# A change to a kernel

A Trainium2 kernel in Tile. Each change is traced through the code before it is run; then its result is given, and at the end why.

## The inputs

From the reference program:

~~~python
D_MODEL = 1024
BATCH = 1
SEQ = 512
DEPTH = 1
DEC_BATCH = 1
DEC_SEQ = 2048
PAST_LEN = 128
D_MIX = D_MODEL
D_A = D_MIX // 2
N_HEADS_A = 4
HEAD_A = D_A // N_HEADS_A
CHUNK_A = 128
D_B = D_MIX - D_A
N_HEADS_B = 4
HEAD_V_B = D_B // N_HEADS_B
D_K_B = D_B // 2
HEAD_K_B = D_K_B // N_HEADS_B
GATE_RANK = 16
GATE_NORMALIZER = 16.0
CHUNK_B = 64
EPS = 1e-6
SPLITS = [D_A, D_A, D_A, D_K_B, D_K_B, D_B, D_B, GATE_RANK, GATE_RANK]
D_IN = sum(SPLITS)
kernel_name = "hybrid_gmlp_gla_bidir_encoder"
_first_inputs = setup_inputs
_narrow_inputs = setup_inputs
_drawn_inputs = setup_inputs
def setup_inputs(seed: int = 0) -> dict:
    key = jax.random.key(seed)
    ks = jax.random.split(key, 16)
    f32 = jnp.float32
    nrm = lambda k, shape, scale: jax.random.normal(k, shape, f32) * scale
    return {
        "x_prompt": nrm(ks[0], (BATCH, SEQ, D_MODEL), 1.0),
        "x_sample": nrm(ks[1], (DEC_BATCH, DEC_SEQ, D_MODEL), 1.0),
        "norm_pre": 1.0 + nrm(ks[2], (DEPTH, D_MODEL), 0.02),
        "w_in": nrm(ks[3], (DEPTH, D_MODEL, D_IN), D_MODEL ** -0.5),
        "w_sp": nrm(ks[4], (DEPTH, N_HEADS_A, CHUNK_A, CHUNK_A), 0.5 * CHUNK_A ** -0.5),
        "b_sp": 1.0 + nrm(ks[5], (DEPTH, N_HEADS_A, CHUNK_A), 0.02),
        "g_v_a": 1.0 + nrm(ks[6], (DEPTH, D_A), 0.02),
        "w_gk_fwd": nrm(ks[7], (DEPTH, GATE_RANK, D_K_B), GATE_RANK ** -0.5),
        "b_gk_fwd": nrm(ks[8], (DEPTH, D_K_B), 0.01),
        "w_gk_bwd": nrm(ks[9], (DEPTH, GATE_RANK, D_K_B), GATE_RANK ** -0.5),
        "b_gk_bwd": nrm(ks[10], (DEPTH, D_K_B), 0.01),
        "g_norm_b": 1.0 + nrm(ks[11], (DEPTH, HEAD_V_B), 0.02),
        "w_out": nrm(ks[12], (DEPTH, D_MIX, D_MODEL), D_MIX ** -0.5),
        "norm_post": 1.0 + nrm(ks[13], (DEPTH, D_MODEL), 0.02),
    }
def setup_inputs(seed=0):
    import zlib
    import numpy as np
    out = dict(_first_inputs(seed))
    spreads = {}
    factors = {'b_sp': 33.92,
     'g_v_a': 63.549,
     'b_gk_fwd': 29.659,
     'b_gk_bwd': 27.66,
     'g_norm_b': 19.428,
     'norm_post': 11.011}
    for name, (base, spread) in spreads.items():
        noise = np.random.default_rng([zlib.crc32(name.encode()), seed]).standard_normal(out[name].shape)
        drawn = base * np.exp(spread * noise) if base else spread * noise
        out[name] = __import__('jax').numpy.asarray(drawn.astype(out[name].dtype))
    for name, factor in factors.items():
        out[name] = (out[name] * factor).astype(out[name].dtype)
    return out
def setup_inputs(seed=0):
    out = dict(_narrow_inputs(seed))
    wider = {'b_sp': 5.27, 'g_v_a': 5.45, 'g_norm_b': 5.3, 'norm_post': 3.1}
    for name, times in wider.items():
        mean = out[name].mean()
        out[name] = (mean + times * (out[name] - mean)).astype(out[name].dtype)
    return out
def setup_inputs(seed=0):
    import zlib
    import numpy as np
    out = dict(_drawn_inputs(seed))
    spreads = {}
    factors = {}
    for name, (base, spread) in spreads.items():
        noise = np.random.default_rng([zlib.crc32(name.encode()), seed]).standard_normal(out[name].shape)
        drawn = base * np.exp(spread * noise) if base else spread * noise
        out[name] = __import__('jax').numpy.asarray(drawn.astype(out[name].dtype))
    for name, factor in factors.items():
        out[name] = (out[name] * factor).astype(out[name].dtype)
    return out
~~~

## The kernel

This version passes the check below.

~~~python
from contextlib import ExitStack
import concourse.bass as bass
import concourse.tile as tile
from concourse import bass_isa, mybir
from concourse._compat import with_exitstack
from concourse.masks import make_identity
F32 = mybir.dt.float32
F32R = mybir.dt.float32r
F16 = mybir.dt.float16
I32 = mybir.dt.int32
AF = mybir.ActivationFunctionType
ALU = mybir.AluOpType
AX = mybir.AxisListType
P = 128
D = 1024
KC = 8
BT = 512
NB = 5
H = 4
DK = 64
EPS = 1e-6
GN = 16.0
COL_U, COL_V, COL_Z, COL_Q, COL_VB, COL_ZB, COL_LR = 0, 512, 1024, 1536, 2048, 2560, 3072
XS = 1024.0
WS = 16384.0
VS = 512.0
@with_exitstack
def tile_hybrid_gmlp_gla(ctx: ExitStack, tc: tile.TileContext, x_prompt, x_sample, norm_pre, w_in,
                         w_sp, b_sp, g_v_a, w_gk_fwd, b_gk_fwd, w_gk_bwd, b_gk_bwd, g_norm_b,
                         w_out, norm_post, y_prompt, y_sample):
    nc = tc.nc
    PSUM = bass.MemoryType.PSUM
    cp = ctx.enter_context(tc.tile_pool(name="const", bufs=1))
    wp = ctx.enter_context(tc.tile_pool(name="wpool", bufs=6))
    hp = ctx.enter_context(tc.tile_pool(name="hpool", bufs=2))
    bp = ctx.enter_context(tc.tile_pool(name="big", bufs=3))
    xp = ctx.enter_context(tc.tile_pool(name="xpool", bufs=2))
    tp = ctx.enter_context(tc.tile_pool(name="temps", bufs=1))
    sp = ctx.enter_context(tc.tile_pool(name="small", bufs=3))
    dp = ctx.enter_context(tc.tile_pool(name="scratch", bufs=1, space=bass.MemoryType.DRAM))
    pj = ctx.enter_context(tc.tile_pool(name="ps_proj", bufs=2, space=PSUM))
    pt = ctx.enter_context(tc.tile_pool(name="ps_tr", bufs=2, space=PSUM))
    psx = ctx.enter_context(tc.tile_pool(name="ps_sc", bufs=1, space=PSUM))
    po = ctx.enter_context(tc.tile_pool(name="ps_out", bufs=2, space=PSUM))
    def xrows(t, n):
        if t < 512:
            return x_prompt[0, t:t + n, :]
        return x_sample[0, t - 512:t - 512 + n, :]
    def yrows(t, n):
        if t < 512:
            return y_prompt[0, t:t + n, :]
        return y_sample[0, t - 512:t - 512 + n, :]
    scr = [dp.tile([P, 4, 5, BT], F32, name=f"scr{b}", tag=f"scr{b}") for b in range(NB)]
    ident = cp.tile([P, P], F32, name="ident")
    make_identity(nc, ident)
    neghalf = cp.tile([P, 4], F32, name="neghalf")
    nc.vector.memset(neghalf, -0.5)
    npre = cp.tile([P, KC], F32, name="npre")
    nc.sync.dma_start(out=npre, in_=norm_pre[0].rearrange("(k p) -> p k", p=P))
    anp = cp.tile([P, KC], F32, name="anp")
    nc.scalar.activation(anp, npre, AF.Abs)
    ones1 = cp.tile([1, P], F32, name="ones1")
    nc.vector.memset(ones1, 1.0)
    early, mains, aux, late = [], [], [], []
    def step(tasks, rev=False):
        for g in list(reversed(tasks) if rev else tasks):
            if next(g, "end") == "end":
                tasks.remove(g)
    def slot(main=None, new=(), first=(), rev=False, bg=0):
        early.extend(first)
        aux.extend(new)
        step(mains)
        step(early)
        step(aux, rev)
        work(bg)
        if main is not None:
            mains.append(main)
            next(main)
        for f in late:
            f()
        late.clear()
    hT = [None] * NB
    def x_stats(xt, junk, name):
        ms = sp.tile([P, 1], F32, name=f"xms{name}", tag="xms")
        nc.scalar.activation(junk, xt, AF.Square, accum_out=ms)
        nc.vector.tensor_scalar(ms, ms, 1.0 / (D * XS * XS), EPS / (XS * XS), op0=ALU.mult, op1=ALU.add)
        nc.gpsimd.tensor_tensor(ms, ms, neghalf[:, 0:1], op=ALU.pow)
        return ms
    def g_xprep(b, i):
        xt = xp.tile([P, D], F32, name=f"x{b}_{i}", tag="x")
        nc.sync.dma_start(out=xt, in_=xrows(b * BT + i * P, P))
        yield
        xs = xp.tile([P, 2, D], F16, name=f"xs{b}_{i}", tag="x")
        ms = x_stats(xt, xs[:, 0, :], f"{b}_{i}")
        yield
        nc.scalar.activation(xs[:, 0, :], xt, AF.Copy, scale=ms)
        nc.vector.scalar_tensor_tensor(xs[:, 1, :], xt, ms, xs[:, 0, :], op0=ALU.mult, op1=ALU.subtract)
        yield
        if i == 0:
            hT[b] = hp.tile([P, KC, 2, BT], F16, name=f"hT{b}", tag="hT")
        for a in range(2):
            nc.sync.dma_start_transpose(out=hT[b][:, :, a, i * P:(i + 1) * P], in_=xs[:, a, :])
    def x0_transpose(i, xt):
        trs = []
        for j in range(2):
            tr = pt.tile([P, 4, P], F32, name=f"xtr{i}_{j}", tag="tr")
            for k in range(4):
                nc.tensor.transpose(tr[:, k, :], xt[:, (4 * j + k) * P:(4 * j + k + 1) * P], ident)
            trs.append(tr)
        return trs
    def x0_hi(i, trs):
        for j in range(2):
            nc.scalar.activation(hT[0][:, 4 * j:4 * j + 4, 0, i * P:(i + 1) * P], trs[j], AF.Copy)
    def x0_lo(i, trs, j):
        nc.vector.tensor_tensor(hT[0][:, 4 * j:4 * j + 4, 1, i * P:(i + 1) * P], trs[j],
                                hT[0][:, 4 * j:4 * j + 4, 0, i * P:(i + 1) * P], op=ALU.subtract)
    def pow2_below(m2, name):
        nc.vector.tensor_scalar(m2, m2, 1e-30, None, op0=ALU.max)
        e = sp.tile([m2.shape[0], 1], F32, name=f"e_{name}", tag=f"s_e{m2.shape[0]}", bufs=2)
        nc.vector.tensor_scalar(e.bitcast(I32), m2.bitcast(I32), 0x7F800000, None, op0=ALU.bitwise_and)
        return e
    def row_bound(mx, name):
        nc.vector.tensor_tensor(mx, mx, anp, op=ALU.mult)
        m1 = sp.tile([P, 1], F32, name=f"m1_{name}", tag="s_m1", bufs=2)
        nc.vector.tensor_reduce(m1, mx, axis=AX.X, op=ALU.max)
        return m1
    def all_max(m1, name):
        m2 = sp.tile([P, 1], F32, name=f"m2_{name}", tag="s_m2", bufs=2)
        nc.gpsimd.partition_all_reduce(m2, m1, channels=P, reduce_op=bass_isa.ReduceOp.max)
        return m2
    def scales(e, name):
        inv = sp.tile([P, 1], F32, name=f"inv_{name}", tag="s_inv", bufs=2)
        nc.vector.reciprocal(inv, e)
        nps = sp.tile([P, KC], F32, name=f"nps_{name}", tag="s_nps", bufs=3)
        nc.vector.tensor_scalar(nps, npre, inv, WS, op0=ALU.mult, op1=ALU.mult)
        ev = cp.tile([P, 1], F32, name=f"ev_{name}")
        nc.vector.tensor_scalar(ev, e, 1.0 / (XS * WS), None, op0=ALU.mult)
        return nps, ev
    w_rows = w_in[0].rearrange("(k p) c -> p k c", p=P)
    def split_k(hi, lo, r, s):
        nc.scalar.activation(hi, r, AF.Copy, scale=s)
        nc.vector.scalar_tensor_tensor(lo, r, s, hi, op0=ALU.mult, op1=ALU.subtract)
    raws, W, EV, EVH = {}, {}, {}, {}
    def wload(col, name, where):
        if where == "big8":
            raws[name] = []
            for j in range(2):
                r = bp.tile([P, 4, 512], F32, name=f"raw_{name}{j}", tag="big8")
                nc.sync.dma_start(out=r, in_=w_rows[:, 4 * j:4 * j + 4, col:col + 512])
                raws[name] += [r[:, k, :] for k in range(4)]
        else:
            pool, tag = (wp, "W") if where == "W" else (hp, "hT")
            r = pool.tile([P, KC, 512], F32, name=f"raw_{name}", tag=tag)
            for j in range(2):
                nc.sync.dma_start(out=r[:, 4 * j:4 * j + 4, :], in_=w_rows[:, 4 * j:4 * j + 4, col:col + 512])
            raws[name] = [r[:, k, :] for k in range(KC)]
    def g_wprep(name):
        mx = sp.tile([P, KC], F32, name=f"mx_{name}", tag="s_mx", bufs=2)
        junk = po.tile([P, 512], F32, name=f"absj_{name}", tag="ok")
        for k in range(0, KC, 2):
            nc.scalar.activation(junk, raws[name][k], AF.Abs, accum_out=mx[:, k:k + 1])
            nc.vector.tensor_reduce(mx[:, k + 1:k + 2], raws[name][k + 1], axis=AX.X, op=ALU.max,
                                    apply_absolute_value=True)
            yield
        m2 = all_max(row_bound(mx, name), name)
        yield
        nps, EV[name] = scales(pow2_below(m2, name), name)
        EVH[name] = cp.tile([P, 1], F32, name=f"evh_{name}")
        nc.vector.tensor_scalar(EVH[name], EV[name], DK ** -0.5 if name == "qk" else 0.5, None, op0=ALU.mult)
        w = wp.tile([P, KC, 2, 512], F16, name=f"w_{name}", tag="W")
        W[name] = w
        pool_k = () if name == "zb" else (2, 5)
        for k in pool_k:
            nc.gpsimd.tensor_tensor(raws[name][k], raws[name][k], nps[:, k:k + 1].to_broadcast([P, 512]), op=ALU.mult)
        for n, k in enumerate([k for k in range(KC) if k not in pool_k]):
            split_k(w[:, k, 0, :], w[:, k, 1, :], raws[name][k], nps[:, k:k + 1])
            yield
            if pool_k and n % 3 == 2:
                k = pool_k[n // 3]
                nc.scalar.activation(w[:, k, 0, :], raws[name][k], AF.Copy)
                nc.gpsimd.tensor_tensor(w[:, k, 1, :], raws[name][k], w[:, k, 0, :], op=ALU.subtract)
                yield
    background = []
    def work(n):
        for _ in range(n):
            while background and next(background[0], "end") == "end":
                background.pop(0)
    def load_lr():
        raws["lr"] = tp.tile([P, KC, 32], F32, name="raw_lr", tag="ga")
        nc.sync.dma_start(out=raws["lr"], in_=w_rows[:, :, COL_LR:COL_LR + 32])
    def g_wprep_lr():
        r = raws["lr"]
        mx = sp.tile([P, KC], F32, name="mx_lr", tag="s_mx", bufs=2)
        nc.vector.tensor_reduce(mx, r, axis=AX.X, op=ALU.max, apply_absolute_value=True)
        m2 = all_max(row_bound(mx, "lr"), "lr")
        yield
        nps, EV["lr"] = scales(pow2_below(m2, "lr"), "lr")
        w = cp.tile([P, KC, 64], F16, name="w_lr")
        W["lr"] = w
        nc.vector.tensor_tensor(r, r, nps.rearrange("p (k o) -> p k o", o=1).to_broadcast([P, KC, 32]), op=ALU.mult)
        nc.scalar.activation(w[:, :, 0:32], r, AF.Copy)
        nc.vector.tensor_tensor(w[:, :, 32:64], r, w[:, :, 0:32], op=ALU.subtract)
    C = {}
    def load_consts():
        C["wsp_raw"] = tp.tile([P, H, P], F32, name="wsp_raw", tag="pr")
        nc.sync.dma_start(out=C["wsp_raw"], in_=w_sp[0].rearrange("h i j -> i h j"))
        C["gk_raw"] = tp.tile([16, 2, H, DK], F32, name="gk_raw", tag="kt")
        nc.sync.dma_start(out=C["gk_raw"][:, 0], in_=w_gk_fwd[0].rearrange("r (h d) -> r h d", d=DK))
        nc.sync.dma_start(out=C["gk_raw"][:, 1], in_=w_gk_bwd[0].rearrange("r (h d) -> r h d", d=DK))
        bgk = C["bgk"] = cp.tile([P, H], F32, name="bgk")
        nc.sync.dma_start(out=bgk[0:64], in_=b_gk_fwd[0].rearrange("(h p) -> p h", p=DK))
        nc.sync.dma_start(out=bgk[64:128], in_=b_gk_bwd[0].rearrange("(h p) -> p h", p=DK))
        bsp = C["bsp"] = cp.tile([P, H, P], F32, name="bsp")
        nc.sync.dma_start(out=bsp, in_=b_sp[0].partition_broadcast(P))
        gv = C["gv"] = cp.tile([P, H], F32, name="gv")
        nc.sync.dma_start(out=gv, in_=g_v_a[0].rearrange("(h p) -> p h", p=P))
        gnorm = C["gnorm"] = cp.tile([P, 1], F32, name="gnorm")
        nc.sync.dma_start(out=gnorm, in_=g_norm_b[0].rearrange("(p o) -> p o", o=1))
    def g_consts():
        jlec = cp.tile([P, P], F32, name="jlec")
        nc.gpsimd.memset(jlec, 1.0)
        nc.gpsimd.affine_select(out=jlec, in_=jlec, compare_op=ALU.is_ge, fill=0.0, base=0,
                                pattern=[[1, P]], channel_multiplier=-1)
        C["jmask"] = jlec.bitcast(I32).rearrange("p (o c) -> p o c", o=1).to_broadcast([P, H, P])
        C["smask"] = smask = cp.tile([P, 2 * BT], F16, name="smask")
        nc.gpsimd.memset(smask, 1.0)
        nc.gpsimd.memset(smask.rearrange("p (c t) -> p c t", t=P)[:, :, 0:1], 0.0)
        gk_hi = tp.tile([16, 2, H, DK], F32R, name="gk_hi", tag="ob")
        nc.vector.tensor_copy(gk_hi, C["gk_raw"])
        gk_lo = tp.tile([16, 2, H, DK], F32R, name="gk_lo", tag="S")
        nc.vector.tensor_tensor(gk_lo, C["gk_raw"], gk_hi.bitcast(F32), op=ALU.subtract)
        wgs = tp.tile([P, H, 2, DK], F32, name="wgs", tag="t3")
        nc.gpsimd.memset(wgs, 0.0)
        yield
        for d in range(2):
            for j, part in enumerate((gk_hi, gk_lo, gk_hi)):
                r0 = 64 * d + 16 * j
                nc.sync.dma_start(out=wgs[r0:r0 + 16, :, d, :], in_=part[:, d].bitcast(F32))
        yield
        wg = C["wg"] = cp.tile([P, H, 2, DK], F32R, name="wg")
        nc.vector.tensor_copy(wg, wgs)
    def g_consts_sp():
        m_sp = sp.tile([P, 1], F32, name="m_sp", tag="s_m1", bufs=2)
        nc.vector.tensor_reduce(m_sp, C["wsp_raw"], axis=AX.XY, op=ALU.max, apply_absolute_value=True)
        m2 = all_max(m_sp, "sp")
        yield
        e_sp = pow2_below(m2, "sp")
        s_sp = sp.tile([P, 1], F32, name="s_sp", tag="s_inv", bufs=2)
        nc.vector.reciprocal(s_sp, e_sp)
        nc.vector.tensor_scalar(s_sp, s_sp, WS, None, op0=ALU.mult)
        nc.vector.tensor_scalar(C["gv"], C["gv"], e_sp, 1.0 / (WS * VS), op0=ALU.mult, op1=ALU.mult)
        wtr = pt.tile([P, H, P], F32, name="wtr", tag="tr")
        def mm():
            for h in range(H):
                nc.tensor.transpose(wtr[:, h, :], C["wsp_raw"][:, h, :], ident)
        late.append(mm)
        yield
        wspT = C["wspT"] = cp.tile([P, H, 2, P], F16, name="wspT")
        split_k(wspT[:, :, 0, :], wspT[:, :, 1, :], wtr, s_sp)
    ab = cp.tile([P, 2, 4 * NB, H], F32, name="ab")
    wst = cp.tile([P, 4 * NB, H], F32, name="wst")
    U = cp.tile([P, H, P], F32, name="U")
    def proj_tok(b, i, w, name):
        ps = pj.tile([P, 512], F32, name=name, tag="pj")
        n = 0
        for k in range(KC):
            for a, c in ((0, 0), (0, 1), (1, 0)):
                nc.tensor.matmul(ps, lhsT=hT[b][:, k, a, i * P:(i + 1) * P], rhs=w[:, k, c, :],
                                 start=(n == 0), stop=(n == 3 * KC - 1))
                n += 1
        return ps
    def proj_ch(b, w, col, name):
        ps = pj.tile([P, 512], F32, name=name, tag="pj")
        n = 0
        for k in range(KC):
            for a, c in ((0, 0), (1, 0), (0, 1)):
                nc.tensor.matmul(ps, lhsT=w[:, k, c, col:col + P], rhs=hT[b][:, k, a, :],
                                 start=(n == 0), stop=(n == 3 * KC - 1))
                n += 1
        return ps
    va = [None] * NB
    vb = [None] * NB
    QE = [None] * NB
    KE = [None] * NB
    lrs = [None] * NB
    ev_v = [None, None]
    def v_stats(b, i, ps, tag):
        v = tp.tile([P, 512], F32, name=f"vf{b}_{i}", tag=tag)
        for j in range(2):
            hs = slice(256 * j, 256 * (j + 1))
            nc.scalar.activation(v[:, hs], ps[:, hs], AF.Gelu_apprx_tanh, scale=ev_v[j])
        st = sp.tile([P, 6], F32, name=f"vst{b}_{i}", tag="vst")
        nc.vector.bn_stats(st, v)
        mv = sp.tile([P, 2], F32, name=f"vmv{b}_{i}", tag="vmv", bufs=4)
        nc.vector.bn_aggr(mv, st)
        rs = sp.tile([P, 1], F32, name=f"vrs{b}_{i}", tag="vrs", bufs=4)
        nc.vector.tensor_scalar(rs, mv[:, 1:2], 1.0 / (VS * VS), EPS / (VS * VS), op0=ALU.mult, op1=ALU.add)
        nc.gpsimd.tensor_tensor(rs, rs, neghalf[:, 0:1], op=ALU.pow)
        return v, mv, rs
    def v_split(b, i, v, mv, rs):
        if i == 0:
            va[b] = tp.tile([P, 4, 2, 512], F16, name=f"va{b}", tag="va")
        nc.vector.tensor_scalar(v, v, mv[:, 0:1], rs, op0=ALU.subtract, op1=ALU.mult)
        hi, lo = va[b][:, i, 0, :], va[b][:, i, 1, :]
        nc.scalar.activation(hi, v, AF.Copy)
        nc.gpsimd.tensor_tensor(lo, v, hi, op=ALU.subtract)
    def g_v(b, i):
        ps = proj_tok(b, i, W["v"], f"pv{b}_{i}")
        yield
        v = v_stats(b, i, ps, ("gu", "th")[i % 2])
        yield
        v_split(b, i, *v)
    gus = {}
    def g_u(b, h):
        pu = proj_ch(b, W["u"], h * P, f"pu{b}_{h}")
        yield
        gus[b, h] = tp.tile([P, BT], F32, name=f"gu{b}_{h}", tag=("gu", "gm", "ga", "gs")[h] if b == 0 else "gu")
        nc.scalar.activation(gus[b, h], pu, AF.Gelu_apprx_tanh, scale=EV["u"])
    def g_z(b, h):
        pz = proj_ch(b, W["z"], h * P, f"pz{b}_{h}")
        yield
        th = tp.tile([P, 4, P], F32, name=f"th{b}_{h}", tag="th")
        t = th.rearrange("p c t -> p (c t)")
        nc.scalar.activation(t, pz, AF.Tanh, scale=EVH["z"])
        nc.vector.scalar_tensor_tensor(t, t, 1.0, pz, op0=ALU.add, op1=ALU.mult)
        nc.gpsimd.tensor_tensor(t, t, gus[b, h], op=ALU.mult)
        sv = pt.tile([P, 4, P], F32, name=f"sv{b}_{h}", tag="tr")
        def mm():
            for i in range(4):
                for n, (a, c) in enumerate(((0, 0), (0, 1), (1, 0))):
                    nc.tensor.matmul(sv[:, i, :], lhsT=va[b][:, i, a, h * P:(h + 1) * P], rhs=C["wspT"][:, h, c, :],
                                     start=(n == 0), stop=(n == 2))
        late.append(mm)
        yield
        t3 = tp.tile([P, 4, P], F32, name=f"t3{b}_{h}", tag="t3")
        nc.vector.scalar_tensor_tensor(t3, sv, C["gv"][:, h:h + 1],
                                       C["bsp"][:, h:h + 1, :].to_broadcast([P, 4, P]), op0=ALU.mult, op1=ALU.add)
        nc.vector.scalar_tensor_tensor(t3, th, EVH["z"], t3, op0=ALU.mult, op1=ALU.mult)
        yield
        nc.sync.dma_start(out=scr[b][:, :, 4, h * P:(h + 1) * P], in_=t3)
    def g_zb(b, i):
        ps = proj_tok(b, i, W["zb"], f"pzb{b}_{i}")
        yield
        th = tp.tile([P, BT], F32, name=f"tb{b}_{i}", tag=("t3", "kt")[i % 2])
        nc.scalar.activation(th, ps, AF.Tanh, scale=EVH["zb"])
        nc.vector.scalar_tensor_tensor(th, th, 1.0, ps, op0=ALU.add, op1=ALU.mult)
        yield
        nc.sync.dma_start(out=scr[b][:, i, 2, :], in_=th)
    def g_vb(b, i):
        ps = proj_tok(b, i, W["vb"], f"pvb{b}_{i}")
        yield
        if i == 0:
            vb[b] = bp.tile([P, 4, 512], F32, name=f"vb{b}", tag="big8")
        nc.scalar.activation(vb[b][:, i, :], ps, AF.Copy, scale=EV["vb"])
    def g_qk(b, c):
        ps = proj_ch(b, W["qk"], c * P, f"pqk{b}_{c}")
        yield
        dst = QE[b] if c < 2 else KE[b]
        s = EVH["qk"] if c < 2 else EV["qk"]
        for hh in range(2):
            h = 2 * (c % 2) + hh
            for d in range(2):
                o = dst[64 * d:64 * d + 64, h, :]
                nc.vector.scalar_tensor_tensor(o, ps[64 * hh:64 * hh + 64, :], s[64 * d:64 * d + 64], o,
                                               op0=ALU.mult, op1=ALU.mult)
        yield
        if c == 1:
            for i in range(4):
                nc.sync.dma_start(out=scr[b][:, i, 1, :].rearrange("p (h t) -> p h t", t=P),
                                  in_=QE[b][:, :, i * P:(i + 1) * P])
    def g_lr(b):
        plr = pt.tile([P, 4, 64], F32, name=f"plr{b}", tag="tr")
        def mm():
            for i in range(4):
                for k in range(KC):
                    for a in range(2):
                        n = 64 if a == 0 else 32
                        nc.tensor.matmul(plr[:, i, 0:n], lhsT=hT[b][:, k, a, i * P:(i + 1) * P],
                                         rhs=W["lr"][:, k, 0:n], start=(k == 0 and a == 0),
                                         stop=(k == KC - 1 and a == 1))
        late.append(mm)
        yield
        t = tp.tile([P, 4, 2, 2, 16], F32, name=f"lrt{b}", tag="gm")
        nc.scalar.activation(t.rearrange("p i a d r -> p i (a d r)"), plr, AF.Copy, scale=EV["lr"])
        l = tp.tile([P, 4, 2, 16], F32, name=f"lrl{b}", tag="ga")
        nc.vector.tensor_tensor(l, t[:, :, 0], t[:, :, 1], op=ALU.add)
        sk = tp.tile([P, 4, 2, 4, 16], F32, name=f"lrk{b}", tag="gs")
        nc.gpsimd.memset(sk[:, :, :, 3, :], 0.0)
        nc.vector.tensor_copy(sk[:, :, :, 0, :].bitcast(F32R), l)
        nc.gpsimd.tensor_copy(sk[:, :, :, 1, :], sk[:, :, :, 0, :])
        nc.vector.tensor_tensor(sk[:, :, :, 2, :].bitcast(F32R), l, sk[:, :, :, 0, :], op=ALU.subtract)
        tr = pt.tile([P, 4, P], F32, name=f"lrtr{b}", tag="tr")
        def tr_mm():
            for i in range(4):
                nc.tensor.transpose(tr[:, i, :], sk[:, i].rearrange("p d g r -> p (d g r)"), ident)
        late.append(tr_mm)
        yield
        o = tp.tile([P, 4, P], F32R, name=f"lr{b}", tag="lrs")
        nc.scalar.activation(o[0:64], tr[0:64], AF.Copy)
        nc.vector.tensor_copy(o[64:128, :, ::-1], tr[64:128])
        lrs[b] = o
    def g_gates(b):
        A = QE[b] = bp.tile([P, H, BT], F32, name=f"QE{b}", tag="big8")
        M = KE[b] = bp.tile([P, H, BT], F32, name=f"KE{b}", tag="big8")
        def gate(h):
            ps = pt.tile([P, 512], F32, name=f"pg{b}_{h}", tag="tr")
            def mm():
                nc.tensor.matmul(ps, lhsT=C["wg"][:, h].rearrange("p g d -> p (g d)"),
                                 rhs=lrs[b].rearrange("p c t -> p (c t)"), start=True, stop=True)
            late.append(mm)
            return ps
        def evac(h, ps):
            bias = C["bgk"][:, h:h + 1]
            nc.scalar.activation(A[:, h, :], ps, AF.Abs, bias=bias)
            nc.vector.tensor_scalar(M[:, h, :], ps, bias, 0.0, op0=ALU.add, op1=ALU.min)
        pg = [gate(0), gate(1)]
        yield
        evac(0, pg[0])
        evac(1, pg[1])
        pg = [gate(2), gate(3)]
        yield
        evac(2, pg[0])
        evac(3, pg[1])
        nc.scalar.activation(A, A, AF.Exp, scale=-1.0)
        yield
        nc.scalar.activation(A, A, AF.Ln, bias=1.0)
        yield
        Av = A.rearrange("p h (c t) -> p h c t", t=P)
        Mv = M.rearrange("p h (c t) -> p h c t", t=P)
        for h in (0, 2):
            nc.vector.tensor_tensor(M[:, h:h + 2], A[:, h:h + 2], M[:, h:h + 2], op=ALU.subtract)
            nc.vector.tensor_tensor_scan(A[:, h:h + 2].rearrange("p h t -> p (h t)"), C["smask"],
                                         M[:, h:h + 2].rearrange("p h t -> p (h t)"), 0.0, op0=ALU.mult, op1=ALU.add)
            if h == 0:
                yield
        mid = Av[:, :, :, 63:64]
        for h in (0, 2):
            nc.gpsimd.tensor_tensor(Mv[64:128, h:h + 2], Av[64:128, h:h + 2, :, ::-1],
                                    mid[64:128, h:h + 2].to_broadcast([64, 2, 4, P]), op=ALU.subtract)
        nc.vector.tensor_tensor(Mv[0:64], Av[0:64], mid[0:64].to_broadcast([64, H, 4, P]), op=ALU.subtract)
        abv = ab[:, :, 4 * b:4 * b + 4, :].rearrange("p a c (h o) -> p a h c o", o=1)
        nc.vector.tensor_copy(abv[:, 0], mid)
        nc.vector.tensor_tensor(abv[:, 1], Av[:, :, :, 127:128], mid, op=ALU.subtract)
        yield
        nc.scalar.activation(A, M, AF.Exp, scale=-1.0 / GN)
        nc.scalar.activation(M, M, AF.Exp, scale=1.0 / GN)
        abb = ab[:, :, 4 * b:4 * b + 4, :]
        nc.scalar.activation(abb, abb, AF.Exp, scale=-1.0 / GN)
        g0 = 4 * b + (1 if b < 2 else 0)
        g1 = 4 * b + 4
        nc.vector.tensor_tensor(wst[0:64, g0:g1, :], ab[0:64, 0, g0:g1, :], ab[0:64, 1, g0 - 1:g1 - 1, :],
                                op=ALU.mult)
        if b == 0:
            nc.vector.tensor_tensor(wst[64:128, 0:3, :], ab[64:128, 0, 0:3, :], ab[64:128, 1, 1:4, :], op=ALU.mult)
        if b == NB - 1:
            nc.vector.tensor_tensor(wst[64:128, 4:19, :], ab[64:128, 0, 4:19, :], ab[64:128, 1, 5:20, :],
                                    op=ALU.mult)
    def decay_row(rows, g):
        n = rows.stop - rows.start
        return wst[rows, g, :].rearrange("p (h o) -> p h o", o=1).to_broadcast([n, H, P])
    def g_gla(b, i):
        g = 4 * b + i
        first = g in (0, 4)
        f, r = slice(0, 64), slice(64, 128)
        tk = slice(i * P, (i + 1) * P)
        X = psx.tile([P, H, P], F32, name=f"X{g}", tag="X")
        Y = psx.tile([P, H, P], F32, name=f"Y{g}", tag="Y")
        tr = pt.tile([P, H, P], F32, name=f"ktr{g}", tag="tr")
        def mm():
            for h in range(H):
                nc.tensor.matmul(X[:, h, :], lhsT=KE[b][f, h, tk], rhs=QE[b][f, h, tk], start=True, stop=True)
                nc.tensor.matmul(Y[:, h, :], lhsT=KE[b][r, h, tk], rhs=QE[b][r, h, tk], start=True, stop=True)
            for h in range(H):
                nc.tensor.transpose(tr[:, h, :], KE[b][:, h, tk], ident)
        late.append(mm)
        yield
        pr = tp.tile([P, H, P], F32, name=f"pr{g}", tag="pr")
        kt = tp.tile([P, H, P], F32, name=f"kt{g}", tag="kt")
        nc.scalar.activation(pr, Y, AF.Copy)
        nc.vector.copy_predicated(pr, C["jmask"], X)
        nc.scalar.activation(kt, tr, AF.Copy)
        yield
        S = tp.tile([P, H, P], F32, name=f"S{g}", tag="S")
        if first:
            nc.gpsimd.memset(S[f], 0.0)
        else:
            nc.gpsimd.tensor_tensor(S[f], U[f], decay_row(f, g), op=ALU.mult)
        kv = po.tile([P, H, P], F32, name=f"kv{g}", tag="ok")
        o = po.tile([P, H, P], F32, name=f"o{g}", tag="ok")
        def kv_mm():
            for h in range(H):
                nc.tensor.matmul(kv[:, h, :], lhsT=kt[:, h, :], rhs=vb[b][:, i, h * P:(h + 1) * P],
                                 start=True, stop=True)
            for h in range(H):
                nc.tensor.matmul(o[:, h, :], lhsT=pr[:, h, :], rhs=vb[b][:, i, h * P:(h + 1) * P],
                                 start=True, stop=True)
        late.append(kv_mm)
        yield
        if first:
            nc.vector.tensor_copy(U[f], kv[f])
        else:
            nc.vector.tensor_tensor(U[f], kv[f], S[f], op=ALU.add)
        nc.scalar.activation(S[r], kv[r], AF.Copy)
        ob = tp.tile([P, H, P], F32, name=f"ob{g}", tag="ob")
        nc.scalar.activation(ob, o, AF.Copy)
        yield
        nc.sync.dma_start(out=scr[b][:, i, 3, :], in_=S)
        nc.sync.dma_start(out=scr[b][:, i, 0, :], in_=ob)
    wo = {}
    npost = []
    R3 = {}
    def g_wout(n, half, j):
        r = xp.tile([P, 2, 512], F32, name=f"wor{n}_{half}_{j}", tag="x")
        k0 = 4 * half + 2 * j
        nc.sync.dma_start(out=r, in_=w_out[0].rearrange("(k p) c -> p k c", p=P)[:, k0:k0 + 2, n * 512:(n + 1) * 512])
        yield
        if j == 0:
            wo[n, half] = wp.tile([P, 4, 2, 512], F32R, name=f"wo{n}_{half}", tag="W")
        w = wo[n, half]
        hi = w[:, 2 * j:2 * j + 2, 0, :]
        nc.scalar.activation(hi, r, AF.Copy)
        nc.vector.tensor_tensor(w[:, 2 * j:2 * j + 2, 1, :], r, hi.bitcast(F32), op=ALU.subtract)
    def g_npost():
        for n in range(2):
            t = tp.tile([P, 512], F32, name=f"npost{n}", tag=("lrs", "gs")[n])
            nc.sync.dma_start(out=t, in_=norm_post[0, n * 512:(n + 1) * 512].partition_broadcast(P))
            npost.append(t)
        yield
    order = [3, 2, 1, 0] + list(range(4 * NB - 1, 3, -1))
    NT = len(order)
    def g_out(t, brief=False):
        g = order[t]
        b, i = g // 4, g % 4
        last = g in (3, 4 * NB - 1)
        if t % 3 == 1:
            L = wp.tile([P, 5, 512], F32, name=f"L{g}", tag="W")
        else:
            L = hp.tile([P, 5, 512], F32, name=f"L{g}", tag="hT")
        nc.sync.dma_start(out=L, in_=scr[b][:, i])
        yield
        if not brief:
            yield
        r = slice(64, 128)
        kvb = L[r, 3, :].rearrange("p (h e) -> p h e", e=P)
        if last:
            nc.vector.tensor_copy(U[r], kvb)
            nc.vector.memset(kvb, 0.0)
        else:
            tmp = tp.tile([P, H, P], F32, name=f"ub{g}", tag="ga")
            nc.vector.tensor_tensor(tmp[r], U[r], decay_row(r, g), op=ALU.mult)
            if g not in (0, 4):
                nc.vector.tensor_tensor(U[r], tmp[r], kvb, op=ALU.add)
            nc.scalar.activation(kvb, tmp[r], AF.Copy)
        ps = po.tile([P, H, P], F32, name=f"oi{g}", tag="ok")
        def mm():
            for h in range(H):
                nc.tensor.matmul(ps[:, h, :], lhsT=L[:, 1, h * P:(h + 1) * P], rhs=L[:, 3, h * P:(h + 1) * P],
                                 start=True, stop=True)
        late.append(mm)
        yield
        o = L[:, 0, :].rearrange("p (h e) -> p h e", e=P)
        nc.vector.tensor_tensor(o, o, ps, op=ALU.add)
        sq = tp.tile([P, H, P], F32, name=f"sq{g}", tag="gm")
        nc.gpsimd.tensor_tensor(sq, o, o, op=ALU.mult)
        if not brief:
            yield
        ms = sp.tile([P, H], F32, name=f"oms{g}", tag="oms")
        nc.vector.tensor_reduce(ms, sq, axis=AX.X, op=ALU.add)
        nc.vector.tensor_scalar(ms, ms, 1.0 / P, EPS, op0=ALU.mult, op1=ALU.add)
        nc.gpsimd.tensor_tensor(ms, ms, neghalf, op=ALU.pow)
        OT = R3["OT"][:, t % 2]
        oa = L[:, 4, :].rearrange("p (k t) -> p k t", t=P)
        nc.scalar.activation(OT[:, 0:4, 0, :], oa, AF.Copy)
        nc.vector.tensor_tensor(OT[:, 0:4, 1, :], oa, OT[:, 0:4, 0, :].bitcast(F32), op=ALU.subtract)
        nc.vector.tensor_scalar(ms, ms, EVH["zb"], None, op0=ALU.mult)
        for h in range(H):
            nc.vector.scalar_tensor_tensor(o[:, h, :], o[:, h, :], ms[:, h:h + 1], L[:, 2, h * P:(h + 1) * P],
                                           op0=ALU.mult, op1=ALU.mult)
        tr = pt.tile([P, H, P], F32, name=f"otr{g}", tag="tr")
        def tr_mm():
            for h in range(H):
                nc.tensor.transpose(tr[:, h, :], o[:, h, :], ident)
        late.append(tr_mm)
        yield
        nc.scalar.activation(OT[:, 4:8, 0, :], tr, AF.Copy, scale=C["gnorm"])
        nc.vector.scalar_tensor_tensor(OT[:, 4:8, 1, :], tr, C["gnorm"], OT[:, 4:8, 0, :].bitcast(F32),
                                       op0=ALU.mult, op1=ALU.subtract)
    ys = {}
    def g_main(t, n):
        g = order[t]
        OT = R3["OT"][:, t % 2]
        ps = pj.tile([P, 512], F32, name=f"py{g}_{n}", tag="pj")
        m = 0
        for k in range(KC):
            w = wo[n, k // 4]
            for a, c in ((0, 0), (0, 1), (1, 0)):
                nc.tensor.matmul(ps, lhsT=OT[:, k, a, :], rhs=w[:, k % 4, c, :],
                                 start=(m == 0), stop=(m == 3 * KC - 1))
                m += 1
        if n == 0:
            if t == 0:
                R3["xres"] = tp.tile([P, 2, D], F32, name="xres", tag="va")
            nc.sync.dma_start(out=R3["xres"][:, t % 2, :], in_=xrows(g * P, P))
        yield
        if n == 0:
            ys[g] = (xp.tile([P, D], F32, name=f"y{g}", tag="x"), sp.tile([P, 2], F32, name=f"yms{g}", tag="yms"))
        y, ms = ys[g]
        junk = tp.tile([P, 512], F16, name=f"junk{g}_{n}", tag="gu")
        nc.scalar.activation(junk, ps, AF.Square, accum_out=ms[:, n:n + 1])
        nc.vector.tensor_tensor(y[:, n * 512:(n + 1) * 512], ps, npost[n], op=ALU.mult)
        if n == 0:
            return
        r = sp.tile([P, 1], F32, name=f"yr{g}", tag="yr")
        nc.vector.tensor_tensor(r, ms[:, 0:1], ms[:, 1:2], op=ALU.add)
        nc.vector.tensor_scalar(r, r, 1.0 / D, EPS, op0=ALU.mult, op1=ALU.add)
        nc.gpsimd.tensor_tensor(r, r, neghalf[:, 0:1], op=ALU.pow)
        if t < NT - 1:
            yield
        for n in range(2):
            cs = slice(n * 512, (n + 1) * 512)
            nc.vector.scalar_tensor_tensor(y[:, cs], y[:, cs], r, R3["xres"][:, t % 2, cs], op0=ALU.mult, op1=ALU.add)
            if t == NT - 1:
                nc.sync.dma_start(out=yrows(g * P, P)[:, cs], in_=y[:, cs])
        if t < NT - 1:
            yield
            nc.sync.dma_start(out=yrows(g * P, P), in_=y)
    ctx.enter_context(tc.manual_schedule())
    hT[0] = hp.tile([P, KC, 2, BT], F16, name="hT0", tag="hT")
    W["v"] = wp.tile([P, KC, 2, 512], F16, name="w_v", tag="W")
    x01 = []
    rawv = []
    def load_v(j):
        r = bp.tile([P, KC, 256], F32, name=f"raw_v{j}", tag="big8")
        for k in (0, 4):
            nc.sync.dma_start(out=r[:, k:k + 4, :], in_=w_rows[:, k:k + 4, COL_V + 256 * j:COL_V + 256 * (j + 1)])
        rawv.append(r)
    def load_x(i):
        xt = xp.tile([P, D], F32, name=f"x0_{i}", tag="x")
        nc.sync.dma_start(out=xt, in_=xrows(i * P, P))
        x01.append(xt)
    load_x(0)
    load_v(0)
    load_x(1)
    x23 = bp.tile([P, 2, D], F32, name="x23", tag="big8")
    nc.sync.dma_start(out=x23, in_=x_prompt[0, 2 * P:4 * P, :].rearrange("(i p) c -> p i c", p=P))
    xs0 = [x01[0], x01[1], x23[:, 0, :], x23[:, 1, :]]
    load_v(1)
    load_lr()
    wload(COL_ZB, "zb", "W")
    load_consts()
    wload(COL_VB, "vb", "W")
    def sq0(i):
        return x_stats(xs0[i].rearrange("p (k c) -> p k c", c=P), hT[0][:, :, 0, i * P:(i + 1) * P], f"0_{i}")
    def maxv(j, k, mx):
        nc.vector.tensor_reduce(mx[:, k:k + 4], rawv[j][:, k:k + 4, :], axis=AX.X, op=ALU.max,
                                apply_absolute_value=True)
    pv = [pj.tile([P, 512], F32, name="pv0_0", tag="pj"), pj.tile([P, 512], F32, name="pv0_1", tag="pj"),
          psx.tile([P, 512], F32, name="pv0_2", tag="X"), psx.tile([P, 512], F32, name="pv0_3", tag="Y")]
    def v0_mm(i, j, k):
        cs = slice(256 * j, 256 * (j + 1))
        for n, (a, c) in enumerate(((0, 0), (0, 1), (1, 0))):
            nc.tensor.matmul(pv[i][:, cs], lhsT=hT[0][:, k, a, i * P:(i + 1) * P], rhs=W["v"][:, k, c, cs],
                             start=(k == 0 and n == 0), stop=(k == KC - 1 and n == 2))
    def v0_split(j, k, nps):
        cs = slice(256 * j, 256 * (j + 1))
        split_k(W["v"][:, k, 0, cs], W["v"][:, k, 1, cs], rawv[j][:, k, :], nps[:, k:k + 1])
    ms0 = sq0(0)
    mx = sp.tile([P, KC], F32, name="mx_v0", tag="s_mx", bufs=2)
    maxv(0, 0, mx)
    nc.scalar.activation(xs0[0], xs0[0], AF.Copy, scale=ms0)
    t0 = x0_transpose(0, xs0[0])
    maxv(0, 4, mx)
    x0_hi(0, t0)
    m1 = row_bound(mx, "v0")
    tm = po.tile([1, P], F32, name="tm_v", tag="ok")
    nc.tensor.transpose(tm, m1, ident)
    ms1 = sq0(1)
    m2 = sp.tile([1, 1], F32, name="m2_v0", tag="s_m21", bufs=1)
    nc.vector.tensor_reduce(m2, tm, axis=AX.X, op=ALU.max)
    e1 = pow2_below(m2, "v0")
    eb = po.tile([P, 1], F32, name="eb_v", tag="ok")
    nc.tensor.matmul(eb, lhsT=ones1, rhs=e1, start=True, stop=True)
    x0_lo(0, t0, 0)
    e0 = sp.tile([P, 1], F32, name="e_v0", tag="s_e128", bufs=2)
    nc.vector.tensor_copy(e0, eb)
    nps, ev_v[0] = scales(e0, "v0")
    x0_lo(0, t0, 1)
    nc.vector.tensor_scalar(xs0[1], xs0[1], ms1, None, op0=ALU.mult)
    t1 = x0_transpose(1, xs0[1])
    for k in range(KC):
        v0_split(0, k, nps)
        v0_mm(0, 0, k)
    x0_hi(1, t1)
    x0_lo(1, t1, 0)
    x0_lo(1, t1, 1)
    for k in range(KC):
        v0_mm(1, 0, k)
    lrw = g_wprep_lr()
    next(lrw)
    ms2 = sq0(2)
    ms3 = sq0(3)
    mx = sp.tile([P, KC], F32, name="mx_v1", tag="s_mx", bufs=2)
    maxv(1, 0, mx)
    nc.vector.tensor_scalar(xs0[2], xs0[2], ms2, None, op0=ALU.mult)
    t2 = x0_transpose(2, xs0[2])
    maxv(1, 4, mx)
    m2 = all_max(row_bound(mx, "v1"), "v1")
    x0_hi(2, t2)
    x0_lo(2, t2, 0)
    x0_lo(2, t2, 1)
    nps, ev_v[1] = scales(pow2_below(m2, "v1"), "v1")
    next(lrw, None)
    nc.vector.tensor_scalar(xs0[3], xs0[3], ms3, None, op0=ALU.mult)
    for k in range(KC):
        v0_mm(2, 0, k)
    t3 = x0_transpose(3, xs0[3])
    for k in range(4):
        v0_split(1, k, nps)
    x0_hi(3, t3)
    x0_lo(3, t3, 0)
    x0_lo(3, t3, 1)
    for k in range(4, KC):
        v0_split(1, k, nps)
    for k in range(KC):
        v0_mm(3, 0, k)
    def g_v0(i0):
        for i in (i0, i0 + 1):
            for k in range(KC):
                v0_mm(i, 1, k)
        yield
        for i in (i0, i0 + 1):
            v = v_stats(0, i, pv[i], ("gu", "th", "S", "ob")[i])
            aux.append(g_v0_split(i, 1 if i < 2 else i - 1, v))
    def g_v0_split(i, wait, v):
        for _ in range(wait):
            yield
        v_split(0, i, *v)
    b = 0
    background.append(g_wprep("zb"))
    slot(g_v0(0), first=[g_lr(b)], new=[g_consts()], bg=5)
    work(14)
    slot(g_v0(2))
    wload(COL_Q, "qk", "hT")
    wload(COL_U, "u", "W")
    background.append(g_wprep("vb"))
    slot(g_zb(b, 0), bg=3)
    slot(g_zb(b, 1), first=[g_gates(b)], bg=5)
    slot(g_zb(b, 2), bg=4)
    slot(g_zb(b, 3), bg=3)
    background.append(g_wprep("qk"))
    slot(g_vb(b, 0), bg=4)
    slot(g_vb(b, 1), bg=5, new=[g_consts_sp()])
    slot(g_vb(b, 2), bg=2)
    slot(g_vb(b, 3), bg=5)
    wload(COL_Z, "z", "hT")
    background.append(g_wprep("u"))
    slot(g_qk(b, 0), bg=6)
    slot(g_qk(b, 2), bg=4)
    slot(g_qk(b, 1), bg=4)
    slot(g_qk(b, 3), bg=4)
    background.append(g_wprep("z"))
    slot(g_u(b, 0), new=[g_gla(b, 0)], bg=4)
    slot(g_u(b, 1), new=[g_xprep(1, 0)], bg=4)
    slot(g_u(b, 2), new=[g_gla(b, 1)], bg=4)
    slot(g_u(b, 3), new=[g_xprep(1, 1)], bg=5)
    slot(g_z(b, 0), new=[g_gla(b, 2)])
    slot(g_z(b, 1), new=[g_xprep(1, 2)])
    slot(g_z(b, 2), new=[g_gla(b, 3)])
    slot(g_z(b, 3), new=[g_xprep(1, 3)])
    for b in range(1, NB):
        units = ([g_v(b, i) for i in range(4)] + [g_zb(b, i) for i in range(4)] + [g_vb(b, i) for i in range(4)]
                 + [g_qk(b, c) for c in (0, 2, 1, 3)] + [f(b, h) for h in range(H) for f in (g_u, g_z)])
        extra = {}
        gates = {0: [g_lr(b)], 4: [g_gates(b)]}
        if b == 1:
            gates = {3: [g_lr(b)], 6: [g_gates(b)]}
        def at(s, *gens):
            extra.setdefault(s, []).extend(gens)
        for i, s in enumerate((16, 18, 20, 22)):
            at(s, g_gla(b, i))
        if b < NB - 1:
            for i, s in enumerate((1, 6, 11, 15)):
                at(s, g_xprep(b + 1, i))
        else:
            for s, (n, half, j) in ((4, (0, 0, 0)), (5, (0, 0, 1)), (8, (0, 1, 0)), (9, (0, 1, 1)),
                                    (22, (1, 0, 0)), (22, (1, 0, 1)), (23, (1, 1, 0)), (23, (1, 1, 1))):
                at(s, g_wout(n, half, j))
            at(14, g_npost())
            at(17, g_out(0))
            at(19, g_out(1))
        for s, u in enumerate(units):
            if b == NB - 1 and s == 17:
                R3["OT"] = wp.tile([P, 2, KC, 2, P], F32R, name="OT", tag="W")
            slot(u, new=extra.get(s, ()), first=gates.get(s, ()))
    for s in range(2 * NT):
        t, n = s // 2, s % 2
        new = []
        if s == 0:
            new = [g_out(2, brief=True), g_out(3)]
        elif n == 0 and t + 3 < NT:
            new = [g_out(t + 3)]
        slot(g_main(t, n), new=new, rev=s > 2)
    for _ in range(4):
        slot()
_INS = ["x_prompt", "x_sample", "norm_pre", "w_in", "w_sp", "b_sp", "g_v_a", "w_gk_fwd", "b_gk_fwd",
        "w_gk_bwd", "b_gk_bwd", "g_norm_b", "w_out", "norm_post"]
_OUTS = [((1, 512, 1024), "float32"), ((1, 2048, 1024), "float32")]
def kernel(**inputs):
    import numpy as _np
    import concourse.bacc as _bacc
    import concourse.tile as _tile
    from concourse import mybir as _mybir
    from concourse.bass_utils import run_bass_kernel_spmd as _run
    nc = _bacc.Bacc("TRN2", target_bir_lowering=False, num_devices=1)
    arrays, args = {}, []
    for name in _INS:
        a = _np.ascontiguousarray(inputs[name])
        arrays[f"in_{name}_dram"] = a
        args.append(nc.dram_tensor(f"in_{name}_dram", a.shape, _mybir.dt.from_np(a.dtype), kind="ExternalInput").ap())
    for i, (shape, dtype) in enumerate(_OUTS):
        dt = _mybir.dt.from_np(_np.dtype(dtype))
        args.append(nc.dram_tensor(f"out_{i}_dram", shape, dt, kind="ExternalOutput").ap())
    with _tile.TileContext(nc) as tc:
        tile_hybrid_gmlp_gla(tc, *args)
    r = _run(nc, [arrays], core_ids=[0])
    got = tuple(r.results[0][f"out_{i}_dram"] for i in range(len(_OUTS)))
    return got
~~~

## The check

Each version is built for the chip and then run in the instruction-level simulator with its race detector on. The run must end, and the outputs must be finite and agree with the reference within bounds. A version can fail by a data race, a semaphore race, a deadlock, NaN or inf, wrong values, a read of memory that it has not written, or a refusal by the build. The simulator fills memory that was never written with NaN and refuses most reads of bytes that still belong to an earlier tile. Tile gives a tile its slot at its first write; tiles of one tag take their slots in the order in which the code first writes them, while other ready work may be reordered; a deadlock over slots is found when the kernel is built. The race detector takes semaphore waits and drains, with what follows from them, as order. Queue order serves between TensorE's matmuls and transposes, except in the row-tile case below; on another engine it does not order a compute instruction's write after an earlier compute instruction's read, whatever the distance. It also counts as data races, when nothing orders them, two engines on one PSUM bank and 32-partition quadrant, reads included; two matmuls from different row tiles of one tiling mode into one bank and quadrant; and two Pool instructions in which different Q7 cores both read or both write the same 16 partitions, the cores being counted from each operand's start partition. A wait on an engine's compute instruction covers its earlier compute instructions. Most reads of SBUF or PSUM bytes last written under another tensor's name are refused, padding included.

## Change 1, to the kernel above

~~~diff
--- before.py
+++ after.py
@@ -100,6 +100,12 @@
             hT[b] = hp.tile([P, KC, 2, BT], F16, name=f"hT{b}", tag="hT")
         for a in range(2):
             nc.sync.dma_start_transpose(out=hT[b][:, :, a, i * P:(i + 1) * P], in_=xs[:, a, :])
+    def x_split(b, i, xt, ms):
+        xs = xp.tile([P, 2, D], F16, name=f"xs{b}_{i}", tag="x")
+        nc.scalar.activation(xs[:, 0, :], xt, AF.Copy, scale=ms)
+        nc.vector.scalar_tensor_tensor(xs[:, 1, :], xt, ms, xs[:, 0, :], op0=ALU.mult, op1=ALU.subtract)
+        for a in range(2):
+            nc.sync.dma_start_transpose(out=hT[b][:, :, a, i * P:(i + 1) * P], in_=xs[:, a, :])
     def x0_transpose(i, xt):
         trs = []
         for j in range(2):
@@ -675,6 +681,7 @@
     tm = po.tile([1, P], F32, name="tm_v", tag="ok")
     nc.tensor.transpose(tm, m1, ident)
     ms1 = sq0(1)
+    ms23 = [sq0(2), sq0(3)]
     m2 = sp.tile([1, 1], F32, name="m2_v0", tag="s_m21", bufs=1)
     nc.vector.tensor_reduce(m2, tm, axis=AX.X, op=ALU.max)
     e1 = pow2_below(m2, "v0")
@@ -695,57 +702,48 @@
     x0_lo(1, t1, 1)
     for k in range(KC):
         v0_mm(1, 0, k)
+    for i in (2, 3):
+        x_split(0, i, xs0[i], ms23[i - 2])
+    mx = sp.tile([P, KC], F32, name="mx_v1", tag="s_mx", bufs=2)
+    maxv(1, 0, mx)
+    maxv(1, 4, mx)
+    m2 = all_max(row_bound(mx, "v1"), "v1")
+    nps, ev_v[1] = scales(pow2_below(m2, "v1"), "v1")
+    for i in (2, 3):
+        for k in range(KC):
+            v0_mm(i, 0, k)
+    for k in range(KC):
+        v0_split(1, k, nps)
     lrw = g_wprep_lr()
     next(lrw)
-    ms2 = sq0(2)
-    ms3 = sq0(3)
-    mx = sp.tile([P, KC], F32, name="mx_v1", tag="s_mx", bufs=2)
-    maxv(1, 0, mx)
-    nc.vector.tensor_scalar(xs0[2], xs0[2], ms2, None, op0=ALU.mult)
-    t2 = x0_transpose(2, xs0[2])
-    maxv(1, 4, mx)
-    m2 = all_max(row_bound(mx, "v1"), "v1")
-    x0_hi(2, t2)
-    x0_lo(2, t2, 0)
-    x0_lo(2, t2, 1)
-    nps, ev_v[1] = scales(pow2_below(m2, "v1"), "v1")
+    background.append(g_wprep("zb"))
+    work(4)
     next(lrw, None)
-    nc.vector.tensor_scalar(xs0[3], xs0[3], ms3, None, op0=ALU.mult)
-    for k in range(KC):
-        v0_mm(2, 0, k)
-    t3 = x0_transpose(3, xs0[3])
-    for k in range(4):
-        v0_split(1, k, nps)
-    x0_hi(3, t3)
-    x0_lo(3, t3, 0)
-    x0_lo(3, t3, 1)
-    for k in range(4, KC):
-        v0_split(1, k, nps)
-    for k in range(KC):
-        v0_mm(3, 0, k)
-    def g_v0(i0):
-        for i in (i0, i0 + 1):
-            for k in range(KC):
-                v0_mm(i, 1, k)
-        yield
-        for i in (i0, i0 + 1):
-            v = v_stats(0, i, pv[i], ("gu", "th", "S", "ob")[i])
-            aux.append(g_v0_split(i, 1 if i < 2 else i - 1, v))
-    def g_v0_split(i, wait, v):
-        for _ in range(wait):
+    work(1)
+    def v1_mm(i):
+        for k in range(KC):
+            v0_mm(i, 1, k)
+    vst = []
+    for i in range(4):
+        v1_mm(i)
+        vst.append(v_stats(0, i, pv[i], ("gu", "th", "S", "ob")[i]))
+        if i == 1:
+            work(8)
+    def g_v0_split(i):
+        yield
+        if i > 1:
             yield
-        v_split(0, i, *v)
+        v_split(0, i, *vst[i])
     b = 0
-    background.append(g_wprep("zb"))
-    slot(g_v0(0), first=[g_lr(b)], new=[g_consts()], bg=5)
-    work(14)
-    slot(g_v0(2))
+    aux.extend([g_consts()] + [g_v0_split(i) for i in range(4)])
+    early.append(g_lr(b))
+    slot()
     wload(COL_Q, "qk", "hT")
     wload(COL_U, "u", "W")
     background.append(g_wprep("vb"))
     slot(g_zb(b, 0), bg=3)
-    slot(g_zb(b, 1), first=[g_gates(b)], bg=5)
-    slot(g_zb(b, 2), bg=4)
+    slot(g_zb(b, 1), bg=5)
+    slot(g_zb(b, 2), first=[g_gates(b)], bg=4)
     slot(g_zb(b, 3), bg=3)
     background.append(g_wprep("qk"))
     slot(g_vb(b, 0), bg=4)
~~~

### Trace

1. The diff, hunk by hunk.
- Hunk 1: new `x_split`: an `xs` tile [P,2,D] F16 in pool `xp`, tag "x" (bufs=2), hi/lo split, two DMA transposes into `hT[b]`.
- Hunk 2: `sq0(2)`, `sq0(3)` move up behind `sq0(1)`; tag "xms" (bufs=3), junk into `hT[0]`.
- Hunk 3a: tiles 2 and 3 use `x_split` instead of PE transposes; the v1, lr and "zb" preparations are reordered (tags s_mx, s_m1, s_m2, s_e128, s_inv, s_nps, "W", "ok").
- Hunk 3b: second-half v matmuls and `v_stats` run inline; `g_v0_split` is rewritten; one `slot()` replaces two.
- Hunk 3c: `g_gates(0)` moves from the `g_zb(b,1)` slot to the `g_zb(b,2)` slot.

2. Tag "xms". ms0, ms1, ms2 take the three slots; ms3 needs that of ms0. The last reader of ms0, `activation(xs0[0], xs0[0], AF.Copy, scale=ms0)`, is traced earlier on ScalarE, so the slot comes free. `x23` is loaded before `sq0(2)` and depends on nothing.

3. `x_split`, tag "x". `x0_0` and `x0_1` are last read by `x0_transpose(0)` and `x0_transpose(1)`, both traced before `x_split`. `xs0_2` and `xs0_3` take their slots; 2·1024·2 = 4096 bytes equals the F32 row. The source `x23` lies in "big8", so no tile waits on itself. It is unscaled here and `scale=ms` is applied once. The transposes are 2-byte, SBUF destination, all on the sync queue: one stream. Both planes of columns 256:512 of `hT[0]` are overwritten before `v0_mm(2,0,k)` and `v0_mm(3,0,k)`.

4. PSUM `pv[i]`. Group j=0 (columns 0:256) ends before group j=1 starts in the same bank. `start` clears bits and keeps data, so `v_stats` reads both halves whole.

5. Small tags, in write order. s_mx: v0, v1, lr, zb; s_e128 and s_inv: v0, v1, lr, zb; s_nps (3 slots): v0, v1, lr, zb, the fourth needing `nps_v0`, last read by `v0_split(0,7)`. Each predecessor's readers are traced earlier. `g_wprep("zb")`: `work(4)` covers four max yields, `work(1)` the `all_max`, `work(8)` the eight splits, which fills `W["zb"]` before `g_zb(0,0)`. Tag "W" then holds w_v, raw_zb, raw_vb, w_zb, raw_u, w_vb: six of six.

6. Slot numbering: S0 is the bare `slot()`, S1–S4 `g_zb` 0–3, S5–S8 `g_vb` 0–3, S9–S12 `g_qk` 0,2,1,3. Order inside a slot: mains, early, aux, work, new main, late.
- `g_lr`: S0 matmuls, S1 split and transposes, S2 sets `lrs[0]`.
- `g_consts`: S0 gk_hi/gk_lo, S1 DMAs into `wgs`, S2 `wg`.
- `g_v0_split`: i=0,1 run `v_split` in S1; i=2,3 in S2.
- `g_gates` starts in S3, after `lrs[0]` and `C["wg"]` exist. Segments: S3 gates, S4 and S5 evac, S6 Ln, S7 and S8 scans, S9 final Exp, which comes before `g_qk(0,0)` reads `QE` in S10.

7. Tag "big8" (3 slots): raw_v0, x23, raw_v1 are all finished before S0. `A` and `M` are first written in S4, `vb[0]` in S6; three live, as the pool allows.

8. Pool `tp` has bufs=1. Which tiles now share tags "S" and "ob" in the prologue?
- `v_stats(0, i, pv[i], ("gu", "th", "S", "ob")[i])` now runs before S0. It writes `vf0_2` into "S" and `vf0_3` into "ob".
- `g_consts` first runs in S0: `gk_hi = tp.tile(..., tag="ob")` written by `nc.vector.tensor_copy(gk_hi, C["gk_raw"])`, and `gk_lo` with `tag="S"` written by `nc.vector.tensor_tensor`.
- Before the change `g_consts` started in the first slot, its DMAs read gk_hi/gk_lo in the second, and `vf0_2`, `vf0_3` were written in the third. The order in each tag is now reversed: `vf0_3` then `gk_hi`, `vf0_2` then `gk_lo`.

9. When is `vf0_3` released? Its accessors in `v_split`, traced in S2, are `nc.vector.tensor_scalar(v, v, mv, rs)`, the ScalarE copy to `hi` and the GpSimd subtract to `lo`. So the VectorE copy into `gk_hi`, traced in S0, needs a slot freed only after a VectorE instruction traced in S2. The Trainium skill, "PSUM — Partial Sum Buffer", states that the VectorE queue is strict FIFO. The prologue runs under `ctx.enter_context(tc.manual_schedule())`; the body of that call is not printed. If it keeps trace order on each engine, the copy sits ahead of the `tensor_scalar` that frees its slot, and the cycle is closed on VectorE alone.

10. Does a cycle remain if ready work may pass the blocked copy? The dependencies of `v_split(0,3)`:
- `vf0_3`, `mv`, `rs` ("vmv", "vrs", bufs=4, four live): written before S0.
- `va[0]`, tag "va": first tile of the tag, free.
With reordering, `v_split(0,2)` and `(0,3)` could run, free "S" and "ob", and the gk chain would follow. The knock-on tags: `wgs` ("t3") is held until `wg`; `tb0_0` ("t3", S2) waits on it; `tb0_1` ("kt") waits on `gk_raw`; these hold "pj" slots, none of which `v_split` needs. By data and slots alone the graph has no cycle, so the cycle exists only with program order held.

11. Which reading do the printed lines support? The kernel interleaves its generators by hand with `slot`, `late` and `work`, under a manual schedule; that machinery sets the instruction order per engine itself. In that order the S0 write of `gk_hi` precedes, by two slots, the last use of the tile in the only "ob" slot. The same inversion holds for `gk_lo` against `vf0_2`, also VectorE against VectorE. On the sync queue the S1 DMAs from gk_hi/gk_lo would stall as well.

12. Remaining places. `lrl0` ("ga", S1) follows `raw_lr`, finished at `next(lrw, None)`. `gu0_0` follows `vf0_0`, released in S1. "tr" tiles: plr (S0), lrtr (S1), pg0/pg1 (S3), pg2/pg3 (S4), `wtr` written in S7's late list after the S5 evacuation. "hT": raw_qk is the second slot beside `hT0`. The values are unchanged in form.

13. Weighing. No race, unwritten read or space fault came out of steps 2–7 and 12. The one fault is the reversed use of the single-slot tags "ob" and "S": `gk_hi` and `gk_lo` are written on VectorE in S0 while `vf0_3` and `vf0_2` are still to be accessed by VectorE in S2. With the traced order kept, this is a slot deadlock found at build. The residual chance of a pass is a scheduler that moves `v_split(0,2)` and `v_split(0,3)` ahead of the blocked copy. The forecast is a deadlock.

Verdict before the run: it deadlocks (chance of passing: 15 in 100).

### Result

The version deadlocked.

~~~text
DeadlockException: Deadlock detected!
Tile gk_hi_583 (needed by I-584, InstTensorCopy from kernel.py::235) is waiting for a slot of tag 'ob' of pool 'temps' (bufs=1); all of that tag's slots are held by vf0_3_566.
If the tiles on a line above must be live at the same time, raise bufs= for their tag or give some of them another tag.
  line 821, in kernel: with _tile.TileContext(nc) as tc:
~~~

## Trying a fix

Steps 8 and 9 found this fault: gk_hi_583 asks for the only slot of tag 'ob' (bufs=1) while vf0_3_566 holds it; "S" has the same inversion. The repair must issue both g_consts stages that write and read gk_hi and gk_lo before v_stats.

~~~diff
--- before.py
+++ after.py
@@ -721,4 +721,7 @@
     next(lrw, None)
     work(1)
+    consts = g_consts()
+    next(consts)
+    next(consts)
     def v1_mm(i):
         for k in range(KC):
@@ -736,5 +739,5 @@
         v_split(0, i, *vst[i])
     b = 0
-    aux.extend([g_consts()] + [g_v0_split(i) for i in range(4)])
+    aux.extend([consts] + [g_v0_split(i) for i in range(4)])
     early.append(g_lr(b))
     slot()
~~~

The six DMAs now end the use of gk_hi and gk_lo before vf0_2 and vf0_3 are written, so both single slots pass forward in trace order. The wg copy falls in the bare slot, ahead of the gate matmuls and of tb0_0 in "t3". Slot counts and space stay the same. The remaining risk is a second fault hidden by the deadlock, such as in the new transposes or the later gates; none shows in the code. Chance of passing: 86 in 100.

The patched version passed the check.

The run confirms the new order of tags "ob" and "S" under the check; it was not run on a chip. The patch cures the fault and keeps the change, but `vf0_2` and `vf0_3` now wait for the `wgs` DMAs. Where the try says "must issue both g_consts stages" "before v_stats", that asks for more than this fault needs: the calls for i=0 and 1 use "gu" and "th", and the second stage's DMAs, on the sync queue, are not queued behind the calls for i=2 and 3; so both stages could come later, after the calls for i=0 and 1. That later placement was not run.

## Why change 1 failed

The rule is in the message: a bufs=1 tag has one slot, and the next tile waits for the last use of the tile in it. The deadlock indicates that `tc.manual_schedule()` held the `gk_hi` copy ahead of the later VectorE `tensor_scalar` on `vf0_3`, without which the slot is never released. Before the change, `g_consts` traced its writes and its DMAs in the first two slots, ahead of the `v_stats` calls of `g_v0(2)`.

On a chip. The build stops while the instructions are being ordered, so no program exists and nothing reaches a chip.

The trace in hindsight. Steps 8 and 9 decided it, and they hold. Step 5 overcounts tag "W" if its list is read as live tiles: `raw_zb` is last read by the splits in `work(8)`, before `w_vb` is written, so five of the six are live then. Steps 9 to 11 rested on `tc.manual_schedule()`, whose body is not printed; the deadlock settles the doubt of step 10, since `v_split(0, 3, ...)` did not pass the blocked copy. The second inversion, `gk_lo` against `vf0_2` in tag "S", was not reported; the patched version does not have it, because the same two `next(consts)` calls come before `vf0_2` is written.

Step 13 calls this the one fault, and step 12 finds none in the remaining places. Both missed an inversion in tag "t3". In S2 the slot steps `mains` before `aux`, so `tb0_0` is traced ahead of the `wg` copy that reads `wgs`, the tile in the only "t3" slot. The `scalar_tensor_tensor` on `tb0_0` is then ahead of that copy on VectorE, and it needs the ScalarE write of `tb0_0`, which waits for the slot. With the traced order held, that is a second cycle. The message did not report it, and the patch removes it too, because the `wg` copy moves to S0.

To carry over. When a change moves a tile's first write or a generator's start in a manually scheduled kernel, list the tiles of each bufs=1 tag in the new write order. Where a tile's last access is traced after the next tile's first write, check whether that access is queued behind the waiting write, or behind something that depends on it. If it is, the slot can never come free. Follow the order inside a slot as well: here `mains` runs before `aux`.
